# A change to a kernel

A Trainium2 kernel in Tile. Each change is traced through the code before it is run; then its result is given, and at the end why.

## The inputs

From the reference program:

~~~python
D_MODEL = 1024
BATCH = 1
SEQ = 1024
DEPTH = 2
N_MIXERS = 2
N_GLA = (DEPTH + 1) // 2
N_DIFF = DEPTH // 2
GLA_HEADS = 4
GLA_DK = D_MODEL // 2
GLA_DV = D_MODEL
GLA_HK = GLA_DK // GLA_HEADS
GLA_HV = GLA_DV // GLA_HEADS
GLA_GATE_RANK = 16
GLA_TAU = 16.0
GLA_CHUNK = 64
DIFF_HEADS = 8
DIFF_HEAD_DIM = D_MODEL // (2 * DIFF_HEADS)
Q_BLOCK = 128
D_FF = -(-8 * D_MODEL // (3 * 256)) * 256
NORM_EPS = 1e-6
SUBLN_EPS = 1e-5
kernel_name = "hybrid_gla_diffattn_swiglu"
_drawn_inputs = setup_inputs
def setup_inputs(seed: int = 0) -> dict:
    key = jax.random.key(seed)
    ks = jax.random.split(key, 20)
    D = D_MODEL
    def w(k, shape, fan_in):
        return jax.random.normal(k, shape, jnp.float32) * fan_in ** -0.5
    def gain(k, shape):
        return 1.0 + 0.02 * jax.random.normal(k, shape, jnp.float32)
    gla_in_w = 2 * GLA_DK + 2 * GLA_DV
    return {
        "x": jax.random.normal(ks[0], (BATCH, SEQ, D), jnp.float32),
        "gla_w_in": w(ks[1], (N_GLA, D, gla_in_w), D),
        "gla_w_gate_a": w(ks[2], (N_GLA, D, GLA_GATE_RANK), D),
        "gla_w_gate_b": w(ks[3], (N_GLA, GLA_GATE_RANK, GLA_DK), GLA_GATE_RANK),
        "gla_b_gate": 0.1 * jax.random.normal(ks[4], (N_GLA, GLA_DK), jnp.float32),
        "gla_norm": gain(ks[5], (N_GLA, GLA_HV)),
        "gla_w_out": w(ks[6], (N_GLA, GLA_DV, D), GLA_DV),
        "diff_w_in": w(ks[7], (N_DIFF, D, 3 * D), D),
        "diff_lam_q1": 0.1 * jax.random.normal(ks[8], (N_DIFF, DIFF_HEAD_DIM), jnp.float32),
        "diff_lam_k1": 0.1 * jax.random.normal(ks[9], (N_DIFF, DIFF_HEAD_DIM), jnp.float32),
        "diff_lam_q2": 0.1 * jax.random.normal(ks[10], (N_DIFF, DIFF_HEAD_DIM), jnp.float32),
        "diff_lam_k2": 0.1 * jax.random.normal(ks[11], (N_DIFF, DIFF_HEAD_DIM), jnp.float32),
        "diff_norm": gain(ks[12], (N_DIFF, 2 * DIFF_HEAD_DIM)),
        "diff_w_out": w(ks[13], (N_DIFF, D, D), D),
        "norm_mixer": gain(ks[14], (DEPTH, D)),
        "norm_ffn": gain(ks[15], (DEPTH, D)),
        "ffn_w_in": w(ks[16], (DEPTH, D, 2 * D_FF), D),
        "ffn_w_out": w(ks[17], (DEPTH, D_FF, D), D_FF),
        "norm_final": gain(ks[18], (D,)),
    }
def setup_inputs(seed=0):
    import zlib
    import numpy as np
    out = dict(_drawn_inputs(seed))
    spreads = {}
    factors = {'gla_norm': 3.797,
     'diff_lam_k1': 8.0,
     'diff_lam_q2': 8.0,
     'diff_norm': 6.419,
     'norm_ffn': 2.761,
     'norm_final': 2.902}
    for name, (base, spread) in spreads.items():
        noise = np.random.default_rng([zlib.crc32(name.encode()), seed]).standard_normal(out[name].shape)
        drawn = base * np.exp(spread * noise) if base else spread * noise
        out[name] = __import__('jax').numpy.asarray(drawn.astype(out[name].dtype))
    for name, factor in factors.items():
        out[name] = (out[name] * factor).astype(out[name].dtype)
    return out
~~~

## The kernel

This version passes the check below. Parts that the changes do not touch are left out, as marked.

~~~python
import math
from contextlib import ExitStack
import concourse.bass as bass
import concourse.tile as tile
from concourse import mybir
from concourse._compat import with_exitstack
F32 = mybir.dt.float32
F32R = mybir.dt.float32r
BF16 = mybir.dt.bfloat16
U8 = mybir.dt.uint8
AF = mybir.ActivationFunctionType
ALU = mybir.AluOpType
AX = mybir.AxisListType
P = 128
S = 1024
D = 1024
KD = D // P
NH = 2
HT = S // NH
GH = 4
CPH = HT // P
# ... lines 22 to 33 left out
LEVELS = (64, 32, 16, 8, 4, 2, 1)
LAMBDA_INIT = 0.8 - 0.6 * math.exp(-0.3 * 1)
def merge(main, filler):
# ... lines 37 to 40 left out
    for i, f in enumerate(main):
        out.append(f)
# ... lines 43 to 48 left out
        self.tiles = tiles
# ... lines 50 to 56 left out
def trunk_kernel(ctx: ExitStack, tc: tile.TileContext, xT, gin, gv, ga, gb, gout,
                 din, dv, dout, fin, foutc, foutd, vecs, lamv, outT):
    nc = tc.nc
    mm = nc.tensor.matmul
    const = ctx.enter_context(tc.tile_pool(name="const", bufs=1))
    xpool = ctx.enter_context(tc.tile_pool(name="xpool", bufs=1))
    hpool = ctx.enter_context(tc.tile_pool(name="hpool", bufs=1))
    tmp = ctx.enter_context(tc.tile_pool(name="tmp", bufs=2))
    ident = const.tile([P, P], F32, name="ident")
    identb = const.tile([P, P], BF16, name="identb")
    ones = const.tile([P, P], F32, name="ones")
    cmask = const.tile([P, P], BF16, name="cmask")
    vec = const.tile([P, 48], F32, name="vec")
    neglam = const.tile([P, 1], F32, name="neglam")
    gdiff = const.tile([P, 1], F32, name="gdiff")
# ... lines 72 to 81 stand in the diff
    nc.vector.memset(eps5, 1e-5)
    nc.gpsimd.affine_select(out=ident, in_=ones, pattern=[[-1, P]], base=0, channel_multiplier=1,
                            compare_op=ALU.is_equal, fill=0.0)
    nc.vector.tensor_copy(out=identb, in_=ident)
    nc.vector.memset(cmask, 0.0)
    nc.gpsimd.affine_select(out=cmask, in_=cmask, pattern=[[-1, P]], base=0, channel_multiplier=1,
                            compare_op=ALU.is_ge, fill=-1e30)
    dots = const.tile([P, 2], F32, name="dots")
    def lam_consts():
        lamb = tmp.tile([P, HT], F32, name="sq", bufs=2)[:, :256].rearrange("p (a b) -> p a b", a=4)
        nc.scalar.dma_start(out=lamb, in_=lamv.partition_broadcast(P))
        pr = tmp.tile([P, HT], F32, name="sq", bufs=2)[:, :128].rearrange("p (a b) -> p a b", a=2)
        for i in range(2):
            nc.vector.tensor_tensor(out=pr[:, i, :], in0=lamb[:, 2 * i, :], in1=lamb[:, 2 * i + 1, :], op=ALU.mult)
        nc.vector.reduce_sum(out=dots, in_=pr, axis=AX.X)
        nc.scalar.activation(out=dots, in_=dots, func=AF.Exp)
        nc.vector.tensor_tensor(out=neglam, in0=dots[:, 1:2], in1=dots[:, 0:1], op=ALU.subtract)
        nc.vector.tensor_scalar(out=neglam, in0=neglam, scalar1=-LAMBDA_INIT, scalar2=None, op0=ALU.add)
        nc.vector.tensor_scalar(out=gdiff, in0=vec[:, 42:43], scalar1=1.0 - LAMBDA_INIT, scalar2=None,
                                op0=ALU.mult)
    wpool = ctx.enter_context(tc.tile_pool(name="wpool", bufs=1))
# ... lines 103 to 105 left out
        for name, bufs in pools:
            PS[name] = pc.enter_context(tc.tile_pool(name=name, bufs=bufs, space=bass.MemoryType.PSUM,
                                                     reuse_waits="tile"))
    def bank(name="A"):
        return PS[name].tile([P, HT], F32, name=f"ps{name}")
    turn = {"i": 3}
    def raw_w():
        return wpool.tile([P, 1024], F32, name="wraw", bufs=2)
    def w_set(i):
        return [wpool.tile([P, 1024], F32R, name=f"w{i}{c}") for c in "hl"]
    def load_w(src):
        raw = raw_w()
        hi, lo = w_set(turn["i"])
        turn["i"] = (turn["i"] + 1) % NW
        nc.sync.dma_start(out=raw, in_=src)
        nc.scalar.copy(out=hi, in_=raw)
        tmp_last["w"] = nc.vector.tensor_tensor(out=lo, in0=raw, in1=hi.bitcast(F32), op=ALU.subtract).ins
        return hi, lo
    def split(hi, lo, src):
        ins = nc.scalar.copy(out=hi, in_=src)
        nc.vector.tensor_tensor(out=lo, in0=src, in1=hi.bitcast(F32), op=ALU.subtract)
        return ins
    def mm3(ps, ahi, alo, bhi, blo, start, stop):
        mm(ps, ahi, bhi, start=start, stop=False)
        mm(ps, ahi, blo, start=False, stop=False)
        mm(ps, alo, bhi, start=False, stop=stop)
    tmp_last = {}
    def exp_ln_table():
        return tc.keep_in_program_order(nc.scalar.preload_act_table_set("natural_log_exp_and_others"))
    def scratch(name):
        return tmp.tile([P, HT], F32, name=name, bufs=2 if name == "sq" else 1)
    def rstd_of(sqsum, n, eps, pool, rs=None, t=None, c=slice(0, HT)):
# ... lines 138 to 150 stand in the diff
            nc.scalar.activation(out=sq[:, c], in_=xt[k][s][:, c], func=AF.Square)
            if acc:
                tmp_last["sq"] = nc.vector.tensor_tensor(out=acc[:, c], in0=acc[:, c], in1=sq[:, c], op=ALU.add).ins
            acc = acc or sq
        return acc
    def rms_stats(s, rs=None):
        return rstd_of(squares(s, range(KD)), D, 1e-6, "A", rs)
    hh = [[None] * NH for _ in range(KD)]
    hl = [[None] * NH for _ in range(KD)]
    def norm_h(gcol, s):
        rs = rms_stats(s)
        for k in range(KD):
            t = tmp.tile([P, HT], F32, name="sq", bufs=2)
            nc.vector.scalar_tensor_tensor(out=t, in0=xt[k][s], scalar=vec[:, gcol + k:gcol + k + 1],
                                           in1=rs, op0=ALU.mult, op1=ALU.mult)
            hh[k][s] = hpool.tile([P, HT], F32R, name=f"hh{k}_{s}")
            hl[k][s] = hpool.tile([P, HT], F32R, name=f"hl{k}_{s}")
            split(hh[k][s], hl[k][s], t)
    def h_of(s):
        return [hh[k][s] for k in range(KD)], [hl[k][s] for k in range(KD)]
    def proj_half(w, s, ps):
        hi, lo = w
        for k in range(KD):
            mm3(ps, hi[:, k * P:(k + 1) * P], lo[:, k * P:(k + 1) * P], hh[k][s], hl[k][s],
                k == 0, k == KD - 1)
    def proj_group(items, s, more):
        for k in range(KD):
            more[k]()
            for (hi, lo), ps in items:
                mm3(ps, hi[:, k * P:(k + 1) * P], lo[:, k * P:(k + 1) * P], hh[k][s], hl[k][s],
                    k == 0, k == KD - 1)
    def out_half(wts, acts, s, m, ps=None):
        ps = bank() if ps is None else ps
# ... lines 184 to 186 left out
        nc.vector.tensor_tensor(out=xt[m][s], in0=xt[m][s], in1=ps, op=ALU.add)
    def first_weights(layer, s):
        w = []
        for i in range(2):
            raw = raw_w()
            nc.sync.dma_start(out=raw, in_=fin[layer, i * DFT])
            blk = []
            for j in range(2):
                hi, lo = [hpool.tile([P, HT], F32R, name=f"h{c}{2 * i + j}_{s}") for c in "hl"]
                split(hi, lo, raw[:, j * HT:(j + 1) * HT])
                blk += [(hi[:, o:o + P], lo[:, o:o + P]) for o in range(0, HT, P)]
            w.append(blk)
        return {"g": w[0], "u": w[1]}
    pcA = ExitStack()
# ... lines 201 to 214 stand in the diff
        nc.scalar.dma_start(out=gbt, in_=gb)
        attn = [gp.tile([P, HT], F32, name=f"attn{i}") for i in range(2)]
        g1 = {}
        umat = gp.tile([P, P], F32, name="umat")
        masks = {}
        tl = {}
        def load_gate():
            hi, lo = load_w(ga)
            v = lambda t: t.rearrange("p (k c) -> p k c", c=P)[:, :, 16:32]
            nc.vector.tensor_copy(out=v(hi), in_=v(lo))
            return hi
        def gate1_steps(w, s, ps):
            def one(k):
                for h in (hh[k][s], hl[k][s]):
# ... lines 229 to 237 stand in the diff
            emit(gate1_steps(load_gate(), s, ps))
            gate1_out(s, ps)
        def build_masks():
            nc.gpsimd.memset(umat, 1.0 / 16.0)
            nc.gpsimd.affine_select(out=umat, in_=umat, pattern=[[1, P]], base=0, channel_multiplier=-1,
# ... lines 243 to 249 stand in the diff
                mk = gp.tile([P, n], U8, name=f"mask{m}")
                if m == 0:
                    nc.gpsimd.affine_select(out=mf, in_=mf, pattern=[[0, CPH], [-1, P]], base=0,
                                            channel_multiplier=1, compare_op=ALU.is_equal, fill=0.0)
                else:
                    nb = P // (2 * m)
                    nc.gpsimd.affine_select(out=mf, in_=mf, pattern=[[0, CPH], [-2 * m, nb], [0, m]], base=0,
                                            channel_multiplier=1, compare_op=ALU.is_ge, fill=0.0)
                    nc.gpsimd.affine_select(out=mf, in_=mf, pattern=[[0, CPH], [2 * m, nb], [0, m]],
                                            base=m - 1, channel_multiplier=-1, compare_op=ALU.is_ge, fill=0.0)
                nc.gpsimd.tensor_copy(out=mk, in_=mf)
# ... lines 261 to 270 stand in the diff
                norm_h(0, 1)
        def norm_early():
            with tc.issue_after(tl["done", NU - 2].ins):
                norm_h(16, 0)
        def qkv_steps(u):
            s, h = divmod(u, GH)
            steps = []
            def qk(which, idx):
                w = load_w(gin[idx])
                ps = bank()
                proj_half(w, s, ps)
                qk_out(which, u, ps)
            def vstep(t, c):
                if t == 0:
                    c["w"] = [load_w(gv[h, i]) for i in range(2)]
                if t % 2 == 0:
                    c["ps"] = bank()
                    tl["v", u, t // 2] = gp.tile([P, 2, 256], F32, name=f"v{t // 2}", bufs=2)
                ps = c["ps"][:, (t % 2) * 256:(t % 2 + 1) * 256]
                o = t * P
                for k in range(KD):
                    hi, lo = c["w"][k // 4]
                    j = (k % 4) * 256
# ... lines 294 to 300 stand in the diff
                steps.append(lambda: qk("k", 4 + h))
            for t in range(CPH):
                steps.append(lambda t=t: vstep(t, cv))
            if u == GH:
                steps = [norm_late, lambda: gate1(1)] + steps
            return steps
        def r_steps(u):
            s, h = divmod(u, GH)
            def rstep(vt):
                w = load_w(gin[8 + 2 * h + vt])
# ... lines 311 to 317 stand in the diff
            s, h = divmod(u, GH)
            c = {}
            steps = []
            at = attn[u % 2]
            def gate():
                zp = bank("B")
                for t in range(CPH):
                    mm(zp[:, t * P:(t + 1) * P], g1[s][:, t * P:(t + 1) * P], gbt[:, h * P:(h + 1) * P],
                       start=True, stop=True)
                e = work()
                nc.scalar.activation(out=e, in_=zp, func=AF.Abs)
                nc.scalar.activation(out=e, in_=e, func=AF.Exp, scale=-1.0)
                nc.scalar.activation(out=e, in_=e, func=AF.Ln, bias=1.0)
                gk = work()
                nc.vector.scalar_tensor_tensor(out=gk, in0=zp, scalar=0.0, in1=e, op0=ALU.min, op1=ALU.subtract)
                bp = bank("B")
                for t in range(CPH):
                    mm(bp[:, t * P:(t + 1) * P], gk[:, t * P:(t + 1) * P], umat, start=True, stop=True)
                tl["b", u] = gp.tile([P, HT], F32, name="b", bufs=2)
                nc.scalar.copy(out=tl["b", u], in_=bp)
            tl["gate", u] = gate
            def level(m):
                q, k, b = tl["q", u], tl["k", u], tl["b", u]
                v4 = lambda t: t.rearrange("p (n two m) -> p n two m", two=2, m=m)
                bv, qv, kv, av = v4(b), v4(q), v4(k), v4(at)
# ... lines 343 to 366 stand in the diff
                for t in range(CPH):
                    sl = slice(t * P, (t + 1) * P)
                    mm(ps[:, sl], k[:, sl], q[:, sl], start=True, stop=True)
                nc.vector.copy_predicated(out=at, mask=masks[0], data=ps)
            def kdec():
                k, b = tl["k", u], tl["b", u]
                c["n"] = CPH if s == 0 else CPH - 1
                kd = work()
                b3 = b.rearrange("p (c t) -> p c t", t=P)
                nc.vector.tensor_tensor(out=kd.rearrange("p (c t) -> p c t", t=P),
                                        in0=b3[:, :, P - 1:P].broadcast_to([P, CPH, P]), in1=b3, op=ALU.subtract)
                nc.scalar.activation(out=kd, in_=kd, func=AF.Exp)
                nc.vector.tensor_tensor(out=kd, in0=kd, in1=k, op=ALU.mult)
                tp = bank("B")
# ... lines 381 to 383 left out
                nc.scalar.copy(out=c["kdT"][:, :c["n"] * P], in_=tp[:, :c["n"] * P])
            def qdec():
                eb = work()
                nc.scalar.activation(out=eb, in_=tl["b", u], func=AF.Exp)
                c["last"] = gp.tile([P, CPH], F32, name="last", bufs=2)
                nc.vector.tensor_copy(out=c["last"], in_=eb.rearrange("p (c t) -> p c t", t=P)[:, :, P - 1])
                nc.vector.tensor_tensor(out=eb, in0=eb, in1=tl["q", u], op=ALU.mult)
                c["qe"] = eb
            def state():
                kdT, last = c["kdT"], c["last"]
                for t in range(c["n"]):
                    if t % 2 == 0:
                        kv = bank("B")
                    cc = s * CPH + t
                    kvp = kv[:, (t % 2) * 256:(t % 2 + 1) * 256]
                    mm(kvp, kdT[:, t * P:(t + 1) * P], tl["v", u, t // 2][:, t % 2, :], start=True, stop=True)
                    if t == CPH - 1:
                        st = gp.tile([P, 256], F32, name=f"sth{h}")
                    else:
                        st = gp.tile([P, 256], F32, name="st", bufs=3)
                    if cc == 0:
                        nc.vector.tensor_copy(out=st, in_=kvp)
                    else:
                        nc.vector.scalar_tensor_tensor(out=st, in0=tl["s", h, cc], scalar=last[:, t:t + 1],
                                                       in1=kvp, op0=ALU.mult, op1=ALU.add)
                    tl["s", h, cc + 1] = st
            def outp(vt):
                ps = bank("B")
                vs = slice(vt * P, (vt + 1) * P)
                for t in range(CPH):
                    cc = s * CPH + t
                    sl = slice(t * P, (t + 1) * P)
                    mm(ps[:, sl], tl["v", u, t // 2][:, t % 2, vs], at[:, sl], start=True, stop=cc == 0)
                    if cc > 0:
                        mm(ps[:, sl], tl["s", h, cc][:, vs], c["qe"][:, sl], start=False, stop=True)
                o = work()
                nc.scalar.copy(out=o, in_=ps)
                c["o", vt] = o
            def norm():
                for vt in range(2):
                    nc.scalar.activation(out=tl["r", u, vt], in_=tl["r", u, vt], func=AF.Silu)
                with tc.issue_after(exp_ln_table().ins):
                    norm2()
            def norm2():
                acc = tmp.tile([P, HT], F32, name="sqacc", bufs=1)
                sq = tmp.tile([P, HT], F32, name="sq", bufs=2)
                nc.scalar.activation(out=acc, in_=c["o", 0], func=AF.Square)
                nc.scalar.activation(out=sq, in_=c["o", 1], func=AF.Square)
                nc.vector.tensor_tensor(out=acc, in0=acc, in1=sq, op=ALU.add)
                rs = rstd_of(acc, 256, 1e-6, "B")
                for vt in range(2):
                    o = c["o", vt]
                    nc.vector.scalar_tensor_tensor(out=o, in0=o, scalar=vec[:, 40 + vt:41 + vt],
                                                   in1=tl["r", u, vt], op0=ALU.mult, op1=ALU.mult)
                    nc.vector.tensor_tensor(out=o, in0=o, in1=rs, op=ALU.mult)
                    oh = gp.tile([P, HT], F32R, name=f"oh{vt}", bufs=2)
                    ol = gp.tile([P, HT], F32R, name=f"ol{vt}", bufs=2)
                    tl["done", u] = split(oh, ol, o)
                    tl["on", u, vt] = (oh, ol)
            steps.append(lambda: level(64))
            steps.append(kdec)
            steps.append(lambda: level(32))
            steps.append(qdec)
            steps.append(lambda: level(16))
            steps.append(state)
            for m in (8, 4, 2, 1):
                steps.append(lambda m=m: level(m))
            steps.append(diag)
            for vt in range(2):
                steps.append(lambda vt=vt: outp(vt))
            steps.append(norm)
            return steps
        def out_steps(*us):
            s = us[0] // GH
            c = {}
            def one(m):
                if m == 0:
                    c["w"] = [load_w(gout[(2 * (u % GH) + i) * P:(2 * (u % GH) + i + 1) * P, :])
# ... lines 462 to 471 stand in the diff
        build_masks()
        lam_consts()
        emit(qkv_steps(0))
        NU = NH * GH
        units = [unit_steps(0)]
        tl["gate", 0]()
        for u in range(NU):
            fill = r_steps(u)
            if u == NU - 1:
                o = out_steps(u - 2, u - 1)
                fill += o[:3] + [norm_early] + o[3:]
            elif 0 < u < NU - 2:
                fill += out_steps(u - 1)
            if u + 1 < NU:
                fill += qkv_steps(u + 1)
            spare["s"] = {0: 1, 1: 1, 2: 1, 4: 0, 5: 0, 6: 0}.get(u)
            st = units[u]
            if u + 1 < NU:
                units.append(unit_steps(u + 1))
                if u + 1 == GH:
                    fill.append(tl["gate", u + 1])
                else:
                    st = st[:7] + [tl["gate", u + 1]] + st[7:]
            emit(merge(st, fill))
# ... lines 496 to 498 left out
    def swiglu(layer, gcol, first_w, last, first=0):
        a, b = first, 1 - first
        KH = KD // 2
        JS = range(KH)
        ND = 2
        tt = nc.vector.tensor_tensor
        with ExitStack() as pc:
            fp = pc.enter_context(tc.tile_pool(name=f"fp{layer}", bufs=1, reuse_waits="tile"))
            acts, W, st, B, c = {}, {0: first_w}, {}, {}, {}
            def ftile(name, shape=HT, dt=F32, bufs=1):
                return fp.tile([P, shape], dt, name=name, bufs=bufs)
# ... lines 510 to 517 left out
            def split_blocks(i, raw):
                hi, lo = w_set(i)
                split(hi, lo, raw)
                return blocks(hi, lo, KD)
            def prep_gate(f):
                raw = load_raw(f)
                g = split_blocks(0, raw)
                W[f] = {"raw_g": raw, "A11": g[:KH], "A12": g[KH:]}
            def prep_up(f):
# ... lines 527 to 532 left out
                w["A22"] = blocks(u[:, :n], u[:, n:], KH)
                tt(out=rg[:, :n], in0=rg[:, :n], in1=ru[:, :n], op=ALU.subtract)
                tt(out=ru[:, :n], in0=ru[:, :n], in1=ru[:, n:], op=ALU.add)
                tt(out=ru[:, n:], in0=ru[:, n:], in1=rg[:, :n], op=ALU.subtract)
                s12 = split_blocks(1, ru)
                tt(out=rg[:, n:], in0=rg[:, n:], in1=ru[:, n:], op=ALU.subtract)
                s34 = split_blocks(2, rg)
                w["S1"], w["S2"], w["S3"], w["S4"] = s12[:KH], s12[KH:], s34[:KH], s34[KH:]
            def prep_direct(f):
                W[f] = {"g": split_blocks(0, load_raw(f)), "u": split_blocks(1, load_raw(DFT + f))}
            def direct(f, s, ks, hs):
                pg, pu = bank("B"), bank("B")
                n = len(ks)
                for i, k in enumerate(ks):
                    for ps, w in ((pg, W[f]["g"]), (pu, W[f]["u"])):
                        mm3(ps, *w[k], *hs[k], i == 0, i == n - 1)
                return pg, pu
# ... lines 550 to 553 left out
            def prod(ps, f, wn, bn, cont=False):
                for i, ((ah, al), (bh, bl)) in enumerate(zip(W[f][wn], B[bn])):
                    s = i == 0 and not cont
                    mm(ps, ah, bh, start=s, stop=False, skip_group_check=cont)
                    mm(ps, ah, bl, start=False, stop=False, skip_group_check=cont)
                    mm(ps, al, bh, start=False, stop=i == KH - 1, skip_group_check=cont)
            def p1(f):
                d = st[f] = {}
                d["A"] = bank("B")
                prod(d["A"], f, "A11", "B11")
                d["p1"] = tmp.tile([P, HT], F32, name="rs", bufs=1)
                tmp_last["p1"] = nc.scalar.copy(out=d["p1"], in_=d["A"]).ins
            def p2(f):
                d = st[f]
                prod(d["A"], f, "A12", "B21", cont=True)
                d["sg"] = silu_tile()
                nc.scalar.activation(out=d["sg"], in_=d["A"], func=AF.Silu)
            def p4(f):
                d = st[f]
                d["D"] = bank("B")
                prod(d["D"], f, "A22", "T4")
            def p6(f):
                d = st[f]
                d["B"] = bank("B")
                prod(d["B"], f, "S2", "T2")
                d["u2"] = scratch("sq")
                tt(out=d["u2"], in0=d["p1"], in1=d["B"], op=ALU.add)
            def p5(f):
                d = st[f]
                d["C"] = bank("B")
                prod(d["C"], f, "S1", "T1")
                d["p5"] = scratch("sqacc")
                tmp_last["p5"] = nc.scalar.copy(out=d["p5"], in_=d["C"]).ins
            def p7(f):
                d = st[f]
                prod(d["B"], f, "S3", "T3", cont=True)
                d["u3"] = scratch("sq")
                tt(out=d["u3"], in0=d["p1"], in1=d["B"], op=ALU.add)
                tt(out=d["p1"], in0=d["u3"], in1=d["D"], op=ALU.add)
                finish(f, a, d["p1"], d["sg"])
            def p3(f):
                d = st[f]
                prod(d["C"], f, "S4", "B22", cont=True)
                tt(out=d["u2"], in0=d["u2"], in1=d["C"], op=ALU.add)
                tmp_last["silu"] = nc.scalar.activation(out=d["u2"], in_=d["u2"], func=AF.Silu).ins
                tt(out=d["u3"], in0=d["u3"], in1=d["p5"], op=ALU.add)
                finish(f, b, d["u3"], d["u2"])
            def finish(f, s, up, gate):
                g, r = divmod(f, 4)
                e = ftile(f"e{c.setdefault('e', 0) % 4}")
                c["e"] += 1
                tt(out=e, in0=up, in1=gate, op=ALU.mult)
# ... lines 606 to 609 left out
            def slots(g):
                ft = lambda ns: [[ftile(f"t{n}{x}{j}", dt=F32R) for x in "hl"] for n in ns for j in JS]
                ht = lambda ks, s: [[hpool.tile([P, HT], F32R, name=f"h{x}{k}_{s}") for x in "hl"] for k in ks]
                if g % 2 == 0:
                    t = ht(range(2, KD), a) + ft((2, 3))
# ... lines 615 to 619 left out
            def stash_steps(g):
                R = {}
                sub = nc.gpsimd.tensor_tensor
                def load():
                    X[g] = slots(g)
                    R.update(zip(("B11", "B12", "B21", "B22"),
                                 [wpool.tile([P, 1024], F32, name=f"w4{x}") for x in "hl"] +
                                 [ftile(f"raw{i}", 1024) for i in range(2)]))
                    for i, n in enumerate(("B11", "B12", "B21", "B22")):
                        nc.sync.dma_start(out=R[n], in_=stash[g][:, i * 1024:(i + 1) * 1024])
                def sp(n, j):
# ... lines 631 to 634 left out
                    with tc.issue_after(tmp_last["S"]):
                        go()
                def comb(n, x, y):
                    dst = {"T1": "B11", "T3": "B12", "T2": "B22", "T4": "B21"}[n]
                    sub(out=R[dst], in0=R[x], in1=R[y], op=ALU.subtract)
# ... lines 640 to 644 left out
            def chunk_load(g, i):
                raw, sm = raw_w(), ftile("sums", 1024)
# ... lines 647 to 651 left out
                op(out=s3, in0=a11, in1=a21, op=ALU.subtract)
                op(out=s2, in0=s1, in1=a11, op=ALU.subtract)
                op(out=s4, in0=a12, in1=s2, op=ALU.subtract)
                return raw, sm
            def chunk(g, i, loaded=None):
                raw, sm = loaded or chunk_load(g, i)
                w = SB[g, i] = {}
                def put(names, hi, lo, o, src):
                    n = len(names) * CW
                    ins = split(hi[:, o:o + n], lo[:, o:o + n], src)
                    for k, nm in enumerate(names):
                        w[nm] = blocks(hi, lo, 2, o + k * CW)
                    if names[0] == "S3":
                        tmp_last["S"] = ins.ins
# ... lines 666 to 669 left out
                else:
# ... lines 671 to 674 left out
                    put(("S4", "S1"), *[hpool.tile([P, HT], F32R, name=f"h{x}{i}_{b}") for x in "hl"], 0,
# ... lines 676 to 680 left out
            def oprod(g, i, n, pools, c=slice(0, HT)):
                wn, xn, bk, tg = PR[n]
                cont = n not in (1, 5, 2)
                if not cont:
                    PB[g, i, bk] = bank(pools[bk])
                ps = PB[g, i, bk][:, c]
                for j, ((ah, al), (bh, bl)) in enumerate(zip(SB[g, i][wn], X[g][xn])):
                    s = j == 0 and not cont
                    bh, bl = bh[:, c], bl[:, c]
                    mm(ps, ah, bh, start=s, stop=False, skip_group_check=cont)
                    mm(ps, ah, bl, start=False, stop=False, skip_group_check=cont)
                    mm(ps, al, bh, start=False, stop=j == 1, skip_group_check=cont)
                for o, s in tg:
                    tt(out=xt[i + o][s][:, c], in0=xt[i + o][s][:, c], in1=ps, op=ALU.add)
            def direct_weights(half):
                w = [[], []]
                for f in range(2):
                    raw = raw_w()
                    nc.sync.dma_start(out=raw, in_=foutd[layer, f])
                    for mh in range(2):
# ... lines 701 to 703 left out
                        else:
                            t = [hpool.tile([P, HT], F32R, name=f"h{x}{KH + k}_{b}") for x in "hl"]
                        split(*t, raw[:, mh * HT:(mh + 1) * HT])
                        w[mh].append(t)
                return w
            def direct_acts(s):
                for j in range(2):
                    if s == a:
                        hi, lo = [hpool.tile([P, HT], F32R, name=f"h{x}{j}_{a}") for x in "hl"]
                    else:
                        hi, lo = [ftile(f"e{2 * j + i}", dt=F32R) for i in range(2)]
# ... lines 715 to 718 left out
            def direct_outp(w, s, ms):
                for m in ms:
                    ps = bank()
# ... lines 722 to 724 left out
                    tt(out=xt[m][s], in0=xt[m][s], in1=ps, op=ALU.add)
            def t_tiles(n, j):
                if n == 1:
                    return [hpool.tile([P, HT], F32R, name=f"h{x}{j}_{b}") for x in "hl"]
                return [ftile(f"t{n}{x}{j}", dt=F32R) for x in "hl"]
            def whole(t, k):
                nc.gpsimd.tensor_tensor(out=t, in0=hh[k][a].bitcast(F32), in1=hl[k][a].bitcast(F32), op=ALU.add)
                return t
            def normed(k, t):
                nc.vector.scalar_tensor_tensor(out=t, in0=xt[k][b], scalar=vec[:, gcol + k:gcol + k + 1],
                                               in1=c["rs"], op0=ALU.mult, op1=ALU.mult)
                return t
            def w_temp(i):
                return [wpool.tile([P, 1024], F32, name=f"w{i}{x}") for x in "hl"]
            def norm_b():
                with tc.issue_after(tmp_last["sq"]):
                    c["t1"] = [whole(ftile(f"t4h{j}"), j) for j in JS]
                    c["t4"] = [whole(ftile(f"t3l{j}"), KH + j) for j in JS]
                h = {}
                c["t2"] = [t[:, o:o + HT] for t in w_temp(2) for o in (0, HT)]
                for j in JS:
                    h[KH + j] = [hpool.tile([P, HT], F32R, name=f"h{x}{KH + j}_{b}") for x in "hl"]
                    split(*h[KH + j], normed(KH + j, c["t2"][j]))
                c["t3"] = [t[:, o:o + HT] for t in w_temp(4) for o in (0, HT)]
                for j in JS:
                    h[j] = ftile(f"t3h{j}", dt=F32R), ftile(f"t4l{j}", dt=F32R)
                    split(*h[j], normed(j, c["t3"][j]))
                B["B22"] = [h[KH + j] for j in JS]
                return h
            def combos():
                t1, t2, t3, t4 = c["t1"], c["t2"], c["t3"], c["t4"]
                for j in JS:
                    tt(out=t1[j], in0=t3[j], in1=t1[j], op=ALU.subtract)
                    nc.gpsimd.tensor_tensor(out=t3[j], in0=t2[j], in1=t3[j], op=ALU.subtract)
                    tt(out=t2[j], in0=t2[j], in1=t1[j], op=ALU.subtract)
                    nc.gpsimd.tensor_tensor(out=t4[j], in0=t4[j], in1=t2[j], op=ALU.subtract)
            def t_split(n):
                B[f"T{n}"] = [t_tiles(n, j) for j in JS]
# ... lines 763 to 772 stand in the diff
                    direct_out(f, a, *ps[f])
            for f in (1, 0):
                direct_out(f, b, *direct(f, b, list(range(KH, KD)) + list(JS), h))
            prep_gate(ND)
            prep_up(ND)
            combos()
            t_split(2)
            p1(ND)
            p6(ND)
            t_split(1)
            p2(ND)
            with tc.issue_after(tmp_last["p1"]):
                t_split(4)
            p5(ND)
            with tc.issue_after(tmp_last["p1"]):
                t_split(3)
            p4(ND)
            p7(ND)
            p3(ND)
            for f in list(range(ND + 1, DFT - 3)) + [DFT - 2, DFT - 1, DFT - 3]:
# ... lines 793 to 806 left out
            with tc.issue_after(tmp_last["p5"]):
                chunk(0, 0, c0)
            emit(s0[1:NA])
            with tc.issue_after(tmp_last["p5"]):
                direct_outp(wd, a, range(3))
                emit(s0[NA:])
                direct_outp(wd, a, range(3, KD))
# ... lines 814 to 821 left out
            for t, g, i, n in order:
# ... lines 823 to 830 left out
                oprod(g, i, n, {"u": "B", "v": "A", "w": "A"})
# ... lines 832 to 838 left out
            with tc.issue_after(tmp_last["silu"]):
                pre = exp_ln_table()
            with tc.issue_after(pre.ins):
                last(lambda: direct_outp(wd, b, range(KD)),
                     lambda n, *c: [oprod(NG - 1, i, n, {"v": "B"}, *c) for i in range(4)])
    def to_attention(direct, blocks):
        for n in (5, 3):
            blocks(n)
        norm_h(8, 0)
        direct()
    swiglu(0, 16, first0, to_attention)
    pcA.close()
    with ExitStack() as pc:
        turn["i"] = 3
        ap = pc.enter_context(tc.tile_pool(name="ap", bufs=1, reuse_waits="tile"))
        psum(pc, ("S", 2), ("O", 1), ("C", 1), ("A", 2))
# ... lines 855 to 858 left out
        tl = {}
        scale = 64 ** -0.5
        def dproj_steps(n):
            cq, ck, cv = {}, {}, {}
            def qstep(s):
                if "w" not in cq:
                    cq["w"] = load_w(din[n])
                ps = bank()
                proj_half(cq["w"], s, ps)
                for m in range(2):
                    src = ps[64 * m:64 * m + 64, :]
                    hi = ap.tile([P, HT], F32R, name=f"qh{m}", bufs=2)
                    nc.scalar.copy(out=hi[0:64, :], in_=src)
                    nc.scalar.copy(out=hi[64:128, :], in_=src)
                    nc.vector.tensor_tensor(out=ql[s][m][0:64, :], in0=src, in1=hi[0:64, :].bitcast(F32),
                                            op=ALU.subtract)
                    tl["q", n, s, m] = (hi, ql[s][m])
            def kstep(s):
                if "w" not in ck:
                    ck["w"] = load_w(din[DH + n])
                ps = bank()
                proj_half(ck["w"], s, ps)
                for m in range(2):
                    src = ps[64 * m:64 * m + 64, :]
                    kk = ap.tile([P, HT], F32R, name=f"kk{m}", bufs=3)
                    nc.scalar.copy(out=kk[0:64, :], in_=src)
                    nc.vector.tensor_tensor(out=kk[64:128, :], in0=src, in1=kk[0:64, :].bitcast(F32),
                                            op=ALU.subtract)
                    tl["k", n, s, m] = kk
            def vstep(t):
                if t == 0:
                    cv["w"] = [load_w(dv[n // 2, i]) for i in range(2)]
                    tl["v", n // 2] = ap.tile([P, 8, 256], F32, name="vd", bufs=1)
                if t % 2 == 0:
                    cv["ps"] = bank()
                ps = cv["ps"][:, (t % 2) * 256:(t % 2 + 1) * 256]
                s, o = t // CPH, (t % CPH) * P
                for k in range(KD):
                    hi, lo = cv["w"][k // 4]
                    j = (k % 4) * 256
                    mm3(ps, hh[k][s][:, o:o + P], hl[k][s][:, o:o + P], hi[:, j:j + 256], lo[:, j:j + 256],
                        k == 0, k == KD - 1)
                if t % 2 == 1:
                    nc.scalar.copy(out=tl["v", n // 2][:, t - 1:t + 1, :].rearrange("p a b -> p (a b)"),
# ... lines 903 to 907 left out
        def att_steps(n, s):
            v = n % 2
            c = {}
            def scores(i):
                W = (i + 1) * P
                o = (i % CPH) * P
                sums = []
                for m in range(2):
                    qh, qlo = tl["q", n, s, m]
# ... lines 917 to 942 left out
            def values(i):
# ... lines 944 to 946 left out
                for b0 in range(0, i + 1, 4):
                    nb = min(4, i + 1 - b0)
# ... lines 949 to 957 left out
            def dnorm():
                if (n, s) == (DH - 1, 0):
                    o, sq, rs, t = [hpool.tile([P, HT], F32, name=f"h{x}_0") for x in ("h4", "l4", "h5", "l5")]
                else:
                    o, sq, rs, t = scratch("sqacc"), scratch("sq"), None, None
                nc.scalar.copy(out=o, in_=c["op"])
                nc.scalar.activation(out=sq, in_=o, func=AF.Square)
                rs = rstd_of(sq, 128, 1e-5, "C", rs, t)
                nc.vector.scalar_tensor_tensor(out=o, in0=o, scalar=gdiff, in1=rs, op0=ALU.mult, op1=ALU.mult)
                if n == DH - 1:
                    oh, ol = [hpool.tile([P, HT], F32R, name=f"h{x}{7 - s}_0") for x in "hl"]
                else:
                    i = 2 * s + 1 if n == DH - 2 else 2 * (n % 2) + s
                    oh, ol = [ap.tile([P, HT], F32R, name=f"do{x}{i}") for x in "hl"]
# ... lines 972 to 984 left out
                        wout["ps"] = PS["S"].tile([P, S], F32, name="sp")
# ... lines 986 to 1019 left out
        for i, (blk, fill, tail, after) in enumerate(blocks):
# ... lines 1021 to 1032 left out
    outs = iter([wpool.tile([P, 1024], F32, name=f"w{i}{x}") for i in range(NW) for x in "hl"] +
                [hpool.tile([P, HT], F32, name=f"h{x}{k}_1") for k in range(2, KD) for x in "hl"])
# ... lines 1035 to 1050 left out
    def finish(direct, blocks):
        cols = slice(0, HT // 2), slice(HT // 2, HT)
        spare = [[hpool.tile([P, HT], F32, name=f"h{x}{k}_1") for x in "hl"] for k in range(2)]
        rs = rms_stats(1)
# ... lines 1055 to 1057 left out
        acc = squares(0, range(KD // 2, KD))
# ... lines 1059 to 1061 left out
        rs = [rstd_of(acc, D, 1e-6, "A", *spare[0], c=cols[0])]
# ... lines 1063 to 1068 left out
def _layout(i):
# ... lines 1070 to 1081 left out
    out["gin"] = mtiles(np.concatenate([gw[:, :1024], gw[:, 2048:]], axis=1))
# ... lines 1083 to 1099 left out
    col = lambda v: v.reshape(-1, P).T
# ... lines 1101 to 1110 left out
def kernel(**inputs):
# ... lines 1112 to 1119 left out
    for name in _ORDER:
        a = lay[name]
        arrays[f"in_{name}"] = a
        args.append(nc.dram_tensor(f"in_{name}", a.shape, _mybir.dt.from_np(a.dtype), kind="ExternalInput").ap())
    args.append(nc.dram_tensor("out_0", (D, S), _mybir.dt.float32, kind="ExternalOutput").ap())
# ... lines 1125 to 1128 left out
~~~

## The check

Each version is built for the chip and then run in the instruction-level simulator with its race detector on. The run must end, and the outputs must be finite and agree with the reference within bounds. A version can fail by a data race, a semaphore race, a deadlock, NaN or inf, wrong values, a read of memory that it has not written, or a refusal by the build. The simulator fills memory that was never written with NaN and refuses most reads of bytes that still belong to an earlier tile. Tile gives a tile its slot at its first write; tiles of one tag take their slots in the order in which the code first writes them, while other ready work may be reordered; a deadlock over slots is found when the kernel is built.

## Change 1, to the kernel above

~~~diff
--- before.py
+++ after.py
@@ -72,10 +72,9 @@
     eps6 = const.tile([P, 1], F32, name="eps6")
     eps5 = const.tile([P, 1], F32, name="eps5")
     xt = [[xpool.tile([P, HT], F32, name=f"x{k}_{s}") for s in range(NH)] for k in range(KD)]
-    def load_x(s):
-        for k in range(KD):
+    def load_x(s, ks=range(KD)):
+        for k in ks:
             nc.sync.dma_start(out=xt[k][s], in_=xT[k * P:(k + 1) * P, s * HT:(s + 1) * HT])
-    load_x(0)
     nc.scalar.dma_start(out=vec, in_=vecs)
     nc.vector.memset(ones, 1.0)
     nc.vector.memset(eps6, 1e-6)
@@ -138,13 +137,14 @@
         ps = bank(pool)[:, c]
         mm(ps, ones, sqsum[:, c], start=True, stop=True)
         rs = (rs or scratch("rs"))[:, c]
-        t = (t or scratch("sq"))[:, c]
+        rstd_chain(ps, rs, (t or scratch("sq"))[:, c], n, eps)
+        return rs
+    def rstd_chain(ps, rs, t, n, eps):
         nc.scalar.activation(out=rs, in_=ps, func=AF.Ln, scale=1.0 / n, bias=eps6 if eps == 1e-6 else eps5)
         tmp_last["rs"] = nc.scalar.activation(out=rs, in_=rs, func=AF.Exp, scale=-0.5).ins
         nc.vector.scalar_tensor_tensor(out=t, in0=ps, scalar=n * eps, in1=rs, op0=ALU.add, op1=ALU.mult)
         nc.vector.scalar_tensor_tensor(out=t, in0=t, scalar=-0.5 / n, in1=rs, op0=ALU.mult, op1=ALU.mult)
         nc.vector.scalar_tensor_tensor(out=rs, in0=t, scalar=1.5, in1=rs, op0=ALU.add, op1=ALU.mult)
-        return rs
     def squares(s, ks, acc=None, c=slice(0, HT)):
         for k in ks:
             sq = scratch("sq") if acc else scratch("sqacc")
@@ -201,14 +201,12 @@
     psum(pcA, ("A", 3), ("B", 5))
     with ExitStack() as pc:
         gp = pc.enter_context(tc.tile_pool(name="gp", bufs=1))
-        with tc.issue_after(nc.scalar.preload_act_table_set("natural_log_exp_and_others").ins):
-            norm_h(0, 0)
         spare = {"s": None, "i": 0}
         def work():
             if spare["s"] is None:
                 return gp.tile([P, HT], F32, name="u", bufs=5)
-            i = spare["i"] = (spare["i"] + 1) % 22
-            if i >= 16:
+            i = spare["i"] = (spare["i"] + 1) % 21
+            if i >= 15:
                 return gp.tile([P, HT], F32, name="u", bufs=5)
             return hpool.tile([P, HT], F32, name="u", tag=f"h{'hl'[i % 2]}{i // 2}_{spare['s']}")
         gbt = gp.tile([P, 512], F32, name="gbt")
@@ -229,9 +227,36 @@
                     mm(ps, w[:, k * P:(k + 1) * P], h, start=k == 0 and h is hh[k][s],
                        stop=k == KD - 1 and h is hl[k][s])
             return [lambda k=k: one(k) for k in range(KD)]
+        scale = {}
+        def first_tokens(k):
+            x, g = xt[k][0], vec[:, k:k + 1]
+            hh[k][0], hl[k][0] = [hpool.tile([P, HT], F32R, name=f"h{c}{k}_0") for c in "hl"]
+            nc.scalar.mul(hh[k][0], x, g)
+            nc.vector.scalar_tensor_tensor(out=hl[k][0], in0=x, scalar=g, in1=hh[k][0].bitcast(F32), op0=ALU.mult,
+                                           op1=ALU.subtract)
+            scale["acc"] = squares(0, [k], scale.get("acc"))
+        def first_scale():
+            acc = scale["acc"]
+            scale["row"] = rstd_of(acc, D, 1e-6, "B", hpool.tile([P, HT], F32, name="hl7_1"))
+            ps = bank("B")[:, :CPH]
+            for t in range(CPH):
+                mm(ps[:, t:t + 1], acc[:, t * P:(t + 1) * P], ones[:, :1], start=True, stop=True)
+            scale["col"], t = [gp.tile([P, CPH], F32, name=f"scale{i}") for i in range(2)]
+            rstd_chain(ps, scale["col"], t, D, 1e-6)
+        def scaled(out, ps, s, f=None):
+            if s == 0:
+                if f is None:
+                    nc.vector.tensor_tensor(out=out, in0=ps, in1=scale["row"], op=ALU.mult)
+                else:
+                    nc.vector.scalar_tensor_tensor(out=out, in0=ps, scalar=f, in1=scale["row"], op0=ALU.mult,
+                                                   op1=ALU.mult)
+            elif f is None:
+                nc.scalar.copy(out=out, in_=ps)
+            else:
+                nc.scalar.mul(out, ps, f)
         def gate1_out(s, ps):
             g1[s] = gp.tile([P, HT], F32, name="g1")
-            nc.vector.tensor_copy(out=g1[s], in_=ps)
+            scaled(g1[s], ps, s)
             nc.vector.memset(g1[s][32:33, :], 1.0)
         def gate1(s):
             ps = bank()
@@ -243,7 +268,7 @@
                                     compare_op=ALU.is_ge, fill=0.0)
             for a in attn:
                 nc.gpsimd.memset(a, 0.0)
-            for m in LEVELS + (0,):
+            for m in LEVELS[2:] + (0,):
                 n = 512 if m == 0 else 256
                 mf = work()[:, :n]
                 nc.gpsimd.memset(mf, 1.0)
@@ -261,10 +286,7 @@
                 masks[m] = mk
         def qk_out(which, u, ps):
             t = gp.tile([P, HT], F32, name=which, bufs=2)
-            if which == "q":
-                nc.scalar.mul(t, ps, 128 ** -0.5)
-            else:
-                nc.scalar.copy(out=t, in_=ps)
+            scaled(t, ps, u // GH, 128 ** -0.5 if which == "q" else None)
             tl[which, u] = t
         def norm_late():
             with tc.issue_after(tl["done", GH - 2].ins):
@@ -294,7 +316,12 @@
                     mm3(ps, hh[k][s][:, o:o + P], hl[k][s][:, o:o + P], hi[:, j:j + 256], lo[:, j:j + 256],
                         k == 0, k == KD - 1)
                 if t % 2 == 1:
-                    nc.scalar.copy(out=tl["v", u, t // 2].rearrange("p a b -> p (a b)"), in_=c["ps"])
+                    v = tl["v", u, t // 2]
+                    if s == 0:
+                        for i in range(2):
+                            nc.scalar.mul(v[:, i, :], c["ps"][:, i * 256:(i + 1) * 256], scale["col"][:, t - 1 + i:t + i])
+                    else:
+                        nc.scalar.copy(out=v.rearrange("p a b -> p (a b)"), in_=c["ps"])
             cv = {}
             if u > 0:
                 steps.append(lambda: qk("q", h))
@@ -311,7 +338,7 @@
                 ps = bank()
                 proj_half(w, s, ps)
                 t = gp.tile([P, HT], F32, name=f"sr{vt}")
-                nc.scalar.copy(out=t, in_=ps)
+                scaled(t, ps, s)
                 tl["r", u, vt] = t
             return [lambda vt=vt: rstep(vt) for vt in range(2)]
         def unit_steps(u):
@@ -343,24 +370,36 @@
                 n = HT // (2 * m)
                 mid = bv[:, :, 0, m - 1:m].broadcast_to([P, n, m])
                 L = work()
-                Lv = v4(L)
+                if m >= 32:
+                    L0, L1 = [L[:, i:i + 256].rearrange("p (n m) -> p n m", m=m) for i in (0, 256)]
+                else:
+                    L0, L1 = [v4(L)[:, :, i, :] for i in range(2)]
                 ps = bank("B")
-                nc.vector.tensor_tensor(out=Lv[:, :, 1, :], in0=bv[:, :, 1, :], in1=mid, op=ALU.subtract)
+                nc.vector.tensor_tensor(out=L1, in0=bv[:, :, 1, :], in1=mid, op=ALU.subtract)
                 if m > 1:
-                    nc.vector.tensor_tensor(out=Lv[:, :, 0, :], in0=mid, in1=bv[:, :, 0, :], op=ALU.subtract)
+                    nc.vector.tensor_tensor(out=L0, in0=mid, in1=bv[:, :, 0, :], op=ALU.subtract)
                     nc.scalar.activation(out=L, in_=L, func=AF.Exp)
-                    nc.vector.tensor_tensor(out=Lv[:, :, 0, :], in0=Lv[:, :, 0, :], in1=kv[:, :, 0, :], op=ALU.mult)
+                    nc.vector.tensor_tensor(out=L0, in0=L0, in1=kv[:, :, 0, :], op=ALU.mult)
                     st = L
                 else:
-                    nc.scalar.activation(out=Lv[:, :, 1, :], in_=Lv[:, :, 1, :], func=AF.Exp)
+                    nc.scalar.activation(out=L1, in_=L1, func=AF.Exp)
                     st = k
-                nc.vector.tensor_tensor(out=Lv[:, :, 1, :], in0=Lv[:, :, 1, :], in1=qv[:, :, 1, :], op=ALU.mult)
+                nc.vector.tensor_tensor(out=L1, in0=L1, in1=qv[:, :, 1, :], op=ALU.mult)
                 nb = n // CPH
+                w = lambda t: t.rearrange("p (n m) -> p n m", m=m)
                 for t in range(CPH):
-                    mm(ps[:, t * 64:(t + 1) * 64].rearrange("p (n m) -> p n m", m=m),
-                       st[:, t * P:(t + 1) * P], Lv[:, t * nb:(t + 1) * nb, 1, :], start=True, stop=True)
-                w = lambda t: t.rearrange("p (n m) -> p n m", m=m)
-                nc.vector.copy_predicated(out=av[:, :, 1, :], mask=w(masks[m]), data=w(ps[:, :256]))
+                    ns = slice(t * nb, (t + 1) * nb)
+                    if m >= 32:
+                        mm(w(ps[:64, t * 64:(t + 1) * 64]), L[:, t * 64:(t + 1) * 64], L1[:, ns, :], start=True, stop=True)
+                    else:
+                        mm(w(ps[:, t * 64:(t + 1) * 64]), st[:, t * P:(t + 1) * P], L1[:, ns, :],
+                           start=True, stop=True)
+                if m >= 32:
+                    for i in range(nb):
+                        nc.vector.tensor_copy(out=av[2 * m * i:2 * m * i + m, i::nb, 1, :],
+                              in_=w(ps[:, :256])[m * i:m * i + m, i::nb, :])
+                else:
+                    nc.vector.copy_predicated(out=av[:, :, 1, :], mask=w(masks[m]), data=w(ps[:, :256]))
             def diag():
                 q, k = tl["q", u], tl["k", u]
                 ps = bank("B")
@@ -462,10 +501,17 @@
                               for u in us for i in range(2)]
                 out_half(c["w"], [tl["on", u, vt] for u in us for vt in range(2)], s, m)
             return [lambda m=m: one(m) for m in range(KD)]
-        w0 = [load_gate(), load_w(gin[0]), load_w(gin[4])]
+        nc.scalar.preload_act_table_set("natural_log_exp_and_others")
+        w0 = []
+        for k in range(KD):
+            load_x(0, [k])
+            first_tokens(k)
+            if k in (1, 3, 5):
+                w0.append(load_gate() if k == 1 else load_w(gin[0 if k == 3 else 4]))
         load_x(1)
         pss = [bank() for _ in range(3)]
         proj_group(list(zip(w0[1:], pss[1:])), 0, gate1_steps(w0[0], 0, pss[0]))
+        first_scale()
         gate1_out(0, pss[0])
         qk_out("q", 0, pss[1])
         qk_out("k", 0, pss[2])
@@ -763,10 +809,11 @@
                 for j in JS:
                     split(*B[f"T{n}"][j], c[f"t{n}"][j])
             prep_direct(1)
-            c["rs"] = rms_stats(b, ftile(f"t2l{KH - 1}"))
             h = [(hh[k][a], hl[k][a]) for k in range(KD)]
             B["B11"], B["B21"] = h[:KH], h[KH:]
-            ps = [direct(f, a, range(KD), h) for f in range(ND)]
+            ps = [direct(0, a, range(KD), h)]
+            c["rs"] = rms_stats(b, ftile(f"t2l{KH - 1}"))
+            ps.append(direct(1, a, range(KD), h))
             h = norm_b()
             with tc.issue_after(tmp_last["rs"]):
                 for f in range(ND):
~~~

### Trace

1. The hunks, in order.
   - `load_x` takes `ks`, and the early `load_x(0)` is removed.
   - `rstd_of` is split, giving `rstd_chain(ps, rs, t, n, eps)`.
   - The GLA prologue drops `norm_h(0, 0)`. `work()` goes from 22/16 to 21/15.
   - New: `first_tokens`, `first_scale` and `scaled`. They touch tags `hh{k}_0`, `hl{k}_0`, `hl7_1`, `sqacc`, `sq`, `scale0`, `scale1` and two B banks.
   - `masks` lose levels 64 and 32.
   - `qk_out`, `vstep`, `rstep` and `gate1_out` apply the scale for half 0.
   - `level(m)` gets a split layout of `L` for m >= 32, a 64-row product and plain copies.
   - The start of the GLA phase interleaves x loads, splits and weight loads.
   - `swiglu` moves `rms_stats(b, ...)` between the two `direct` calls.

2. Algebra of the deferred norm. Half 0 now keeps `hh + hl = x*g`, without rstd. Every consumer of that half needs one factor of rstd per token. The consumers are gate1, q, k, r (tokens on the free axis) and v (tokens on partitions). `gate1_out` calls `scaled(g1[s], ps, s)` and only then memsets row 32 to 1.0, so the bias row stays unscaled. `qk_out` uses `u // GH`, which is 0 for u = 0..3. `rstep` passes `s`. The query factor `128 ** -0.5` goes in as `f`. `vstep` handles s == 0 itself. All five are covered, and half 1 still goes through `norm_h(0, 1)` with plain copies.

3. Is `scale["col"]` the right number? `mm(ps[:, t:t+1], acc[:, t*P:(t+1)*P], ones[:, :1])` has the 128 tokens of chunk t as stationary columns, so output row p is the sum over features of token t*128+p. At vstep t=1, i=0 reads column 0 and i=1 reads column 1. At t=3 the columns are 2 and 3. Four start=True products share one bank. Per the Trainium skill's PSUM page, a starting matmul clears bits and not data, and none of the four accumulates, so all four columns survive. `rstd_chain` runs on [128, 4] with one PSUM input per VectorE instruction. That closes.

4. Is `acc` complete and whole? k=0 gives `squares(0, [0], None)`, which writes `sqacc` and returns it. k=1..7 write `sq` (two slots) and add into `acc`. Between k=0 and `first_scale`, `load_x`, `load_gate`, `load_w` and `proj_group` also run, and none takes `sqacc`. The next `sqacc` tile is in `norm2`, later in code order.

5. Does anything take the slot of `scale["row"]` while it is live? It sits in tag `hl7_1`. `work()` with i in 0..14 names even i `hh0..hh7` and odd i `hl0..hl6`, so i=13 gives `hl6` and i=14 gives `hh7`. `hl7` is never named; the old bound of 16 would have reached it at i=15. The next `hl7_1` tile comes from `norm_h(0, 1)` in `norm_late`, first among `qkv_steps(4)`. In u=3 the fill is `r_steps(3)`, `out_steps(2)`, `qkv_steps(4)`, so the last row reader (`rstep` of u=3) is coded before it. The new write waits on those readers, and they wait on nothing behind it.

6. Can the new rotation deadlock tag `u` (5 slots)? Six consecutive calls, i=15..20, take `u`. The visible calls per unit are level 64, kd, level 32, qe, 16, 8, the two of the next gate, 4, 2, 1, o0 and o1: 13, or 14 if the unseen kdT is one. Taking 14, unit 0 uses i=1..14. Unit 1 puts 64, kd, kdT, 32, qe, 16 in `u`, and the level 64 product is finished by then. Unit 2 puts e, gk, 4, 2, 1, o0 there, and e is dead. With 13, unit 1 starts at i=14, so kd, 32, qe, 16, 8, e take `u`; kd is dead once transposed. In unit 2, starting at i=6, the six are gk, 4, 2, 1, o0, o1, where gk is already dead. Each sixth tile finds a finished one.

7. `level(64)`: n=4, nb=1. `L0` is columns 0..255 and `L1` columns 256..511, each [128, 4, 64]. Both are written before `Exp` reads all 512 columns. For t=0, `L[:, 0:64]` is stationary and `L1[:, 0:1, :]` moving, giving 64 rows by 64 columns. The copy writes rows 0..63 of `av[:, 0::1, 1, :]`. The old mask had rows p >= 0 and p <= 63, the same region.

8. `level(32)`: n=8, nb=2. For t=3, columns 192..255 are `L0` blocks 6 and 7, and `ns` is 6..8. Rows 0..31 are keys of the even block and rows 32..63 keys of the odd one. Copy i=0 goes from PSUM rows 0:32, blocks 0,2,4,6, to rows 0:32. Copy i=1 goes from PSUM rows 32:64, blocks 1,3,5,7, to rows 64:96. The old mask for block 1 was 64 <= p <= 95, so they match. Starts are on quadrant boundaries; the shift across partitions is the kind that `hi[64:128, :]` from `ps[0:64]` already makes. Rows 64..127 of this bank are not written, and nothing reads them. Levels 16..1 keep their products, `v4(L)` views and masks.

9. Are the dropped masks read anywhere? `masks[m]` is now read only for m < 32, and `masks[0]` in `diag`. Both are built by `LEVELS[2:] + (0,)`. Space falls by 512 B of masks against two 16-byte tiles.

10. Operands. `nc.scalar.mul(hh[k][0], x, g)` and the v scaling pass a [128, 1] operand. The Trainium skill's ScalarE page gives ACTIVATE a per-partition pointer scale. Whether the `mul` wrapper takes one is not printed. VectorE then writes `hl = x*g - hh` in F32R, so both halves come from writers with an F32R output. `vec` is loaded before, in code order.

11. Does the later `scale = 64 ** -0.5` break the closures, since it rebinds the same function variable? It runs in the attention part, after every GLA step has been emitted. `rstd_chain` uses `scale` only as a keyword. That closes.

12. The bare `preload_act_table_set` carries no data. Square and copies are filler functions in every set, and a load is placed before any activation that needs one, so its position costs time only.

13. `swiglu`: `direct(0)` takes two B banks, `rms_stats` an A bank, and `direct(1)` two more B banks, the same total as before. `c["rs"]` is set before `norm_b` reads it through `normed`. `tmp_last["sq"]` and `tmp_last["rs"]` are also set before their uses. `ps` stays a list of two pairs. `direct_out` is coded after all of these, as before.

14. Weighing. No fault was found. The riskiest new access is `scale["row"]` in `hl7_1`, beside work tiles in the same pool; `if i >= 15` closes it, with `r_steps(3)` coded ahead of `norm_late`. The remaining doubt is the tensor operand of `nc.scalar.mul`, plus lines left out near kdT. The forecast is a pass.

Verdict before the run: it passes the check (chance of passing: 86 in 100).

### Result

The version passed the check.

## Why change 1 passed

A near version deadlocked:

~~~text
DeadlockException: Deadlock detected!
Tile psA_281 (needed by I-282, InstMatmult from kernel.py::138) is waiting for a slot of tag 'psA' (without tag= or offset=, a tile's tag is its name) of pool 'A' (bufs=3); all of that tag's slots are held by psA_213, psA_214, psA_215.
Tile w1h_688 (needed by I-691, InstTensorCopy from kernel.py::120) is waiting for a slot of tag 'w1h' (without tag= or offset=, a tile's tag is its name) of pool 'wpool' (bufs=1); all of that tag's slots are held by w1h_358.
[cut]
~~~

From that version to this one:

~~~diff
--- before.py
+++ after.py
@@ -238,5 +238,5 @@
         def first_scale():
             acc = scale["acc"]
-            scale["row"] = rstd_of(acc, D, 1e-6, "A", hpool.tile([P, HT], F32, name="hl7_1"))
+            scale["row"] = rstd_of(acc, D, 1e-6, "B", hpool.tile([P, HT], F32, name="hl7_1"))
             ps = bank("B")[:, :CPH]
             for t in range(CPH):
~~~

The easiest place to break is the bank that `first_scale` takes. `pss = [bank() for _ in range(3)]` fills all three slots of `psum(pcA, ("A", 3), ("B", 5))`. Those banks are read only by `gate1_out`, `qk_out("q", ...)` and `qk_out("k", ...)`, coded after `first_scale()`. Through `scaled`, each of those reads also takes `scale["row"]`, which `rstd_of` builds from its own product.

The near version took that product's bank with `"A"`. Its message fits exactly: `psA_281`, needed by the `InstMatmult` I-282, waits while psA_213, psA_214 and psA_215 hold the tag. Line 138 is the `mm` in `rstd_of`. The three holders are numbered in a row, and the 64 matmuls of `proj_group` and the `hl7_1` tile fit exactly between psA_215 and psA_281, so they are the three `pss` banks. The product cannot start until one is read, and none can be read until the product has given the row. The `w1h_688` line is likely a consequence: later weights queue behind stalled products.

With `"B"`, the row product and the column product take two of five banks, and nothing else visible holds B at that point. The deciding rule comes from the message and the code: a tag with bufs=3 gives no fourth slot until a holder's readers are done. Tile finds this while building, so the near version yields no program for a chip.

The rest holds too: every half 0 projection is scaled once, `if i >= 15` keeps `work()` off `hl7_1`, and the 32 and 64 level copies cover the old mask regions.

The trace in hindsight. The forecast was right, but the trace did not weigh the riskiest line. Step 1 lists "two B banks" and step 13 counts banks for `swiglu`, yet no step asks why `first_scale` must avoid A while three A banks are open. Steps 2, 3, 5, 7 and 8 recount correctly.

Step 6, in its 13-call case, says "the six are gk, 4, 2, 1, o0, o1". From i=6, gk gets i=13 and level 4 gets i=14; only 2, 1, o0 and o1 (15..18) take `u`.

Step 12 says "Square and copies are filler functions in every set". The Trainium skill's ScalarE page names relu, copy, identity and abs there, not Square.

The pass settles step 10's guess about `nc.scalar.mul` for build and simulator, and step 6's unseen kdT lines for deadlock.

To carry over. When a rescale is deferred until after a projection, check that the product computing the scale does not take a PSUM bank from a tag whose slots are all held by results whose only readers need that scale.
